# A change to a kernel

A Trainium2 kernel in Tile. Each change is traced through the code before it is run; then its result is given, and at the end why.

## The inputs

From the reference program:

~~~python
D_MODEL = 1024
BATCH = 1
SEQ = 256
DEPTH = 1
ATTN_HEADS = 8
ATTN_HEAD_DIM = 64
ATTN_WIDTH = ATTN_HEADS * ATTN_HEAD_DIM
MOBA_BLOCK = 256
MOBA_TOPK = 3
Q_BLOCK = 128
MLSTM_HEADS = 4
MLSTM_HEAD_DIM = 128
MLSTM_WIDTH = MLSTM_HEADS * MLSTM_HEAD_DIM
MLSTM_CHUNK = 128
CONV_K = 4
SPLIT_SIZES = (ATTN_WIDTH, ATTN_WIDTH, ATTN_WIDTH,
               MLSTM_WIDTH, MLSTM_WIDTH, MLSTM_WIDTH, MLSTM_WIDTH,
               MLSTM_HEADS, MLSTM_HEADS,
               D_MODEL, D_MODEL)
IN_WIDTH = sum(SPLIT_SIZES)
N_GROUPS = 4
EXPERTS_PER_GROUP = 8
N_EXPERTS = N_GROUPS * EXPERTS_PER_GROUP
TOPK_IN_GROUP = 2
EXPERT_FF = 512
ROW_BLOCK = 256
PLE_DIM = 256
EPS = 1e-6
kernel_name = "hybrid_moba_mlstm_hmoe_block"
~~~

The reference program's inputs, by name, type and shape:

~~~text
x: float32 [1, 256, 1024]
p: float32 [1, 1, 256, 256]
mix_norm_g: float32 [1, 1024]
w_in: float32 [1, 1024, 5640]
b_gate: float32 [1, 2048]
conv_w: float32 [1, 4, 1024]
conv_b: float32 [1, 1024]
mlstm_if_b: float32 [1, 8]
mlstm_norm_g: float32 [1, 512]
w_up_attn: float32 [1, 512, 1024]
w_up_mlstm: float32 [1, 512, 1024]
w_out: float32 [1, 1024, 1024]
ffn_norm_g: float32 [1, 1024]
router_group_w: float32 [1, 1024, 4]
router_group_b: float32 [1, 4]
router_expert_w: float32 [1, 1024, 32]
router_expert_b: float32 [1, 32]
expert_w_gate: float32 [1, 32, 1024, 512]
expert_w_up: float32 [1, 32, 1024, 512]
expert_w_down: float32 [1, 32, 512, 1024]
ple_norm_g: float32 [1, 1024]
w_ple_gate: float32 [1, 1024, 1024]
w_ple_proj: float32 [1, 256, 1024]
final_norm_g: float32 [1024]
~~~

## The kernel

This version passes the check below. Parts that the changes do not touch are left out, as marked.

~~~python
from contextlib import ExitStack
import concourse.bass as bass
import concourse.tile as tile
from concourse import mybir
from concourse.bass import ds
from concourse._compat import with_exitstack
F32 = mybir.dt.float32
F32R = mybir.dt.float32r
BF16 = mybir.dt.bfloat16
I32 = mybir.dt.int32
U32 = mybir.dt.uint32
AF = mybir.ActivationFunctionType
OP = mybir.AluOpType
AX = mybir.AxisListType
PSUM = bass.MemoryType.PSUM
P = 128
T = 256
NB = 2
D = 1024
KD = 8
HA, DA = 8, 64
HM, DM = 4, 128
NE, NG, EG = 32, 4, 8
FF = 512
EPS = 1e-6
CAP = 32
QUAD = 4
NQ = NE // QUAD
ESTR = 256
NITEM = 16
NEG = -1.0e30
NRING = 10
LOOP_AT = 3
IN_OFF = dict(aq=0, ak=512, av=1024, mq=1536, mk=2048, mv=2560, mo=3072, mi=3584, mf=3588,
              ga=3592, gm=4616)
@with_exitstack
def layer(ctx: ExitStack, tc: tile.TileContext, A, dbg=None):
    nc = tc.nc
    mm = nc.tensor.matmul
    const = ctx.enter_context(tc.tile_pool(name="const", bufs=1))
    keep = ctx.enter_context(tc.tile_pool(name="keep", bufs=1))
    ring = ctx.enter_context(tc.tile_pool(name="ring", bufs=NRING))
    small = ctx.enter_context(tc.tile_pool(name="small", bufs=2))
    front = ExitStack()
    fc = front.enter_context(tc.tile_pool(name="fc", bufs=1))
    def slot(shape, dt=F32, name="wt"):
        return ring.tile(shape, dt, name=name, tag="ring")
    h = keep.tile([P, NB, D], F32, name="h")
    y = keep.tile([P, NB, D], F32, name="y")
    x_v = A["x"].rearrange("o (b p) d -> p (o b) d", p=P)
    g1r = fc.tile([KD, P], F32, name="g1r")
# ... lines 52 to 54 left out
    rows = fc.tile([76, P], F32, name="rows")
# ... lines 56 to 69 left out
    wif = fc.tile([P, KD, 8], F32, name="wif")
    w_in = A["w_in"].rearrange("o d n -> (o d) n")
    ifb = fc.tile([36, 1], F32, name="ifb")
    def load_if():
        nc.sync.dma_start(out=wif, in_=w_in[:, 3584:3592].rearrange("(k p) n -> p k n", p=P))
        ifb_v = A["mlstm_if_b"].rearrange("o n -> n o")
        nc.sync.dma_start(out=ifb[0:4], in_=ifb_v[0:4])
        nc.sync.dma_start(out=ifb[32:36], in_=ifb_v[4:8])
    wr = fc.tile([P, KD, 8 + NE], F32, name="wr")
    rb = fc.tile([P, 8 + NE], F32, name="rb")
    nc.gpsimd.memset(wr[:, :, NG:8], 0.0)
    nc.gpsimd.memset(rb[:, NG:8], -3.0e38)
    def load_router():
        nc.sync.dma_start(out=wr[:, :, 0:NG],
                            in_=A["router_group_w"].rearrange("o (k p) n -> p (o k) n", p=P))
        nc.sync.dma_start(out=wr[:, :, 8:],
                            in_=A["router_expert_w"].rearrange("o (k p) n -> p (o k) n", p=P))
        nc.sync.dma_start(out=rb[:, 0:NG], in_=A["router_group_b"].to_broadcast([P, NG]))
        nc.sync.dma_start(out=rb[:, 8:], in_=A["router_expert_b"].to_broadcast([P, NE]))
    def load_cols(src, c0, first=False):
        t = slot([P, KD, 512])
        v = src[:, c0:c0 + 512].rearrange("(k p) n -> p k n", p=P)
        if first:
            for f in range(4):
                nc.sync.dma_start(out=t[:, :, f * P:(f + 1) * P], in_=v[:, :, f * P:(f + 1) * P])
            return t
        for q in range(2):
            nc.sync.dma_start(out=t[:, 4 * q:4 * q + 4], in_=v[:, 4 * q:4 * q + 4])
        return t
    def load_rows(src, k0):
        t = slot([P, 4, D])
        v = src[k0 * P:(k0 + 4) * P].rearrange("(k p) n -> p k n", p=P)
        for q in range(2):
            nc.sync.dma_start(out=t[:, 2 * q:2 * q + 2], in_=v[:, 2 * q:2 * q + 2])
        return t
    ident = const.tile([P, P], F32, name="ident")
# ... lines 106 to 108 left out
    mhalf = const.tile([P, 8], F32, name="mhalf")
    nc.gpsimd.memset(mhalf, -0.5)
    XT = slot([P, 2, KD, T], F32R, name="XT")
    nc.gpsimd.memset(XT[:, 0, 0, 0:2].bitcast(F32), 0.0)
    x_hi, x_lo = XT[:, 0], XT[:, 1]
    RW = slot([P, 4096], F32, name="RW")
    raw = RW[:, 0:8 * (T + 3)].rearrange("p (f t) -> p f t", f=8)
    nc.gpsimd.memset(raw[:, :, 0:3], 0.0)
    QK = slot([P, 2, 8, T], F32, name="QK")
    nc.gpsimd.memset(QK[:, 0, 0, 0:1], 0.0)
    aqk, qkc = QK[:, 0], QK[:, 1]
    VV = slot([P, 4096], F32, name="VV")
    av = VV[:, 0:1024].rearrange("p (b n) -> p b n", b=NB)
# ... lines 122 to 130 left out
    YS = slot([P, 2, 2, 4, T], F32R, name="YS")
    nc.gpsimd.memset(YS[:, 0, 0, 0, 0:2].bitcast(F32), 0.0)
    ya_hi, ya_lo, ym_hi, ym_lo = YS[:, 0, 0], YS[:, 0, 1], YS[:, 1, 0], YS[:, 1, 1]
    GT = slot([P, 2, 8, T], F32, name="GT")
# ... lines 135 to 146 left out
    MT = slot([P, 2, KD, T], F32R, name="MT")
    nc.gpsimd.memset(MT[:, 0, 0, 0:2].bitcast(F32), 0.0)
    m_hi, m_lo = MT[:, 0], MT[:, 1]
    identb = const.tile([P, P], BF16, name="identb")
    nc.gpsimd.tensor_copy(out=identb, in_=ident)
    mneg = fc.tile([P, P], BF16, name="mneg")
# ... lines 153 to 155 left out
    mpos = fc.tile([P, P], BF16, name="mpos")
# ... lines 157 to 159 left out
    lower = const.tile([P, P], BF16, name="lower")
# ... lines 161 to 163 left out
    onesb = const.tile([P, P], BF16, name="onesb")
    nc.gpsimd.memset(onesb, 1.0)
    iota_e = const.tile([P, NE], F32, name="iota_e")
    nc.gpsimd.iota(iota_e, pattern=[[1, NE]], base=0, channel_multiplier=0,
                   allow_small_or_imprecise_dtypes=True)
    ones_e = const.tile([P, NE], F32, name="ones_e")
    nc.gpsimd.memset(ones_e, 1.0)
    slot_code = const.tile([P, QUAD, CAP], F32, name="slot_code")
    nc.gpsimd.iota(slot_code, pattern=[[ESTR, QUAD], [1, CAP]], base=0, channel_multiplier=0,
                   allow_small_or_imprecise_dtypes=True)
    ones4 = fc.tile([HM, T], F32, name="ones4")
    nc.gpsimd.memset(ones4, 1.0)
    def rstd_of(out, ss, n, width):
        nc.vector.tensor_scalar(out, ss, 1.0 / n, EPS, op0=OP.mult, op1=OP.add)
        nc.gpsimd.tensor_tensor(out, out, mhalf[:, 0:width], op=OP.pow)
    psf = front.enter_context(tc.tile_pool(name="psf", bufs=2, space=PSUM))
    stage = front.enter_context(tc.tile_pool(name="stage", bufs=3))
    wk = front.enter_context(tc.tile_pool(name="wk", bufs=2))
    def split(dst_hi, dst_lo, src, scale=None):
        if scale is None:
            ins = nc.scalar.activation(dst_hi, src, AF.Copy)
            nc.vector.tensor_tensor(dst_lo, src, dst_hi.bitcast(F32), op=OP.subtract)
        else:
            ins = nc.scalar.activation(dst_hi, src, AF.Copy, scale=scale)
            nc.vector.scalar_tensor_tensor(dst_lo, src, scale, dst_hi.bitcast(F32),
                                           op0=OP.mult, op1=OP.subtract)
        return ins
    pg1 = psf.tile([P, 512], F32, name="pg1", tag="tp")
    nc.tensor.transpose(pg1[:, 0:KD], g1r, ident[0:KD, 0:KD])
    g1c = fc.tile([P, KD], F32, name="g1c")
    nc.vector.tensor_copy(out=g1c, in_=pg1[:, 0:KD])
    cols = const.tile([P, 76], F32, name="cols")
    bgh = fc.tile([P, 16], F32, name="bgh")
    def col(nm, i):
        return cols[:, col_of[nm] + i:col_of[nm] + i + 1]
    def load_columns():
        pcol = psf.tile([P, 512], F32, name="pcol", tag="tp")
        nc.tensor.transpose(pcol[:, 0:76], rows, ident[0:76, 0:76])
        nc.vector.tensor_copy(out=cols, in_=pcol[:, 0:76])
        nc.vector.tensor_scalar(bgh, cols[:, col_of["bg"]:col_of["bg"] + 16], 0.5, None, op0=OP.mult)
    for k in range(0, KD, 2):
        pt = psf.tile([P, 2, T], F32, name="pt", tag="tp")
        for kk in range(2):
            for b in range(NB):
                nc.tensor.transpose(pt[:, kk, b * P:(b + 1) * P], h[:, b, (k + kk) * P:(k + kk + 1) * P], ident)
        for kk in range(2):
            last = split(x_hi[:, k + kk], x_lo[:, k + kk], pt[:, kk], scale=g1c[:, k + kk:k + kk + 1])
    ss = small.tile([P, 8], F32, name="ss")
    r1 = small.tile([P, 8], F32, name="r1", bufs=1)
    for b in range(NB):
        sq = nc.scalar.activation(y[:, b], h[:, b], AF.Square, accum_out=ss[:, b:b + 1])
        tc.add_manual_dep(sq.ins, last.ins.name, mybir.DependencyInfo(
# ... lines 216 to 219 left out
    prt = psf.tile([P, 512], F32, name="prt", tag="tp")
    for b in range(NB):
        nc.tensor.transpose(prt[:, b * P:(b + 1) * P], r1[:, b:b + 1].to_broadcast([P, P]), ident)
    rT = fc.tile([P, T], F32, name="rT")
    nc.vector.tensor_copy(out=rT, in_=prt[:, 0:T])
    def proj_T(wt, kn, nf, ahi, alo, out):
        for f in range(0, nf):
            for k4 in range(0, kn, 4):
                whi = stage.tile([P, 4, P], F32R, name="whi", tag="whi")
                wlo = stage.tile([P, 4, P], F32R, name="wlo", tag="wlo")
                split(whi, wlo, wt(k4, f))
                for kk in range(4):
                    k = k4 + kk
                    mm(out[:, f], whi[:, kk], ahi[:, k], start=(k == 0), stop=False)
                    mm(out[:, f], whi[:, kk], alo[:, k], start=False, stop=False)
                    mm(out[:, f], wlo[:, kk], ahi[:, k], start=False, stop=(k == kn - 1))
    def proj_N(wt, ahi, alo, outs):
        for k in range(KD):
            whi = stage.tile([P, 512], F32R, name="whi", tag="whi")
            wlo = stage.tile([P, 512], F32R, name="wlo", tag="wlo")
            split(whi, wlo, wt[:, k])
            for b in range(NB):
                bs = slice(b * P, (b + 1) * P)
                mm(outs[b], ahi[:, k, bs], whi, start=(k == 0), stop=False)
                mm(outs[b], ahi[:, k, bs], wlo, start=False, stop=False)
                mm(outs[b], alo[:, k, bs], whi, start=False, stop=(k == KD - 1))
    def chunk_T(wt, evac):
        for half in range(2):
            po = psf.tile([P, 2, T], F32, name="po", tag="po", bufs=3)
            proj_T(lambda k, f: wt[:, k:k + 4, half * 256 + f * P:half * 256 + f * P + P], KD, 2, x_hi, x_lo, po)
            evac(2 * half, po)
    rT2 = rT[:, None, :].to_broadcast([P, 2, T])
    for ci, nm in enumerate(("mq", "mk")):
        def evac(f, po, ci=ci):
            i0 = ci * 4 + f
            nc.vector.tensor_tensor(raw[:, i0:i0 + 2, 3:], po, rT2, op=OP.mult)
        chunk_T(wts[nm], evac)
    def conv(i):
        acc = wk.tile([P, T], F32, name="acc", tag="pr")
        nc.scalar.activation(acc, raw[:, i, 0:T], AF.Identity, scale=col("cw", i), bias=col("cb", i))
        for c in range(1, 4):
            nc.vector.scalar_tensor_tensor(acc, raw[:, i, c:c + T], col("cw", 8 * c + i), acc,
                                           op0=OP.mult, op1=OP.add)
        nc.scalar.activation(qkc[:, i], acc, AF.Tanh, scale=0.5)
        nc.vector.scalar_tensor_tensor(qkc[:, i], qkc[:, i], 1.0, acc, op0=OP.add, op1=OP.mult)
    def evac_q(f, po):
        nc.vector.tensor_tensor(aqk[:, f:f + 2], po, rT2, op=OP.mult)
    def evac_k(f, po):
        nc.vector.tensor_tensor(aqk[:, 4 + f:4 + f + 2], po, rT2, op=OP.mult)
    amc = fc.tile([P, NB, 2, HM], F32, name="amc")
    def if_gates():
# ... lines 271 to 274 left out
        pif = psf.tile([P, 2, T], F32, name="pif", tag="po", bufs=3)
# ... lines 276 to 285 left out
        nc.scalar.activation(t0, t0, AF.Exp, scale=-1.0)
        nc.scalar.activation(t0, t0, AF.Ln, bias=1.0)
# ... lines 288 to 293 left out
        pam = psf.tile([P, 512], F32, name="pam", tag="tp")
# ... lines 295 to 300 left out
    def token_proj(nm):
        outs = [psf.tile([P, 512], F32, name="po", tag="po", bufs=3) for _ in range(NB)]
        proj_N(wts[nm], x_hi, x_lo, outs)
        for b in range(NB):
            if nm == "av":
                nc.scalar.activation(av[:, b], outs[b], AF.Copy, scale=r1[:, b:b + 1])
            elif nm == "mv":
                nc.scalar.activation(mva[:, b, :, 0:DM], outs[b].rearrange("p (h d) -> p h d", h=HM), AF.Copy,
                                     scale=r1[:, b:b + 1])
            else:
                nc.scalar.activation(smo[:, b], outs[b], AF.Tanh, scale=r1[:, 2 + b:3 + b])
                nc.gpsimd.tensor_scalar(smo[:, b], smo[:, b], 1.0, 1.0, op0=OP.mult, op1=OP.add)
    def attention(hp):
        pyy = psf.tile([P, 512], F32, name="pyy", tag="at", bufs=3)
        for s in range(2):
            rs_ = slice(64 * s, 64 * s + 64)
            pa = psf.tile([P, 512], F32, name="pa", tag="at", bufs=3)
            for b in range(NB):
                c = slice(0, 128) if b == 0 else slice(128, 384)
                dg = slice(0, 128) if b == 0 else slice(256, 384)
                mm(pa[:, c], aqk[rs_, hp, b * P:(b + 1) * P], aqk[rs_, 4 + hp, 0:P * (b + 1)],
                   start=True, stop=False)
                mm(pa[:, dg], identb, mneg, start=False, stop=True)
            st = small.tile([P, 8], F32, name="st", tag="st")
            nc.vector.tensor_reduce(st[:, 0:1], pa[:, 0:128], axis=AX.X, op=OP.max)
            nc.vector.tensor_reduce(st[:, 1:2], pa[:, 128:384], axis=AX.X, op=OP.max)
            nc.vector.tensor_scalar(st[:, 0:2], st[:, 0:2], -(DA ** -0.5), None, op0=OP.mult)
            pr = wk.tile([P, 384], F32, name="pr", tag="pr")
            nc.scalar.activation(pr[:, 0:128], pa[:, 0:128], AF.Exp, bias=st[:, 0:1], scale=DA ** -0.5,
                                 accum_out=st[:, 2:3])
            nc.scalar.activation(pr[:, 128:384], pa[:, 128:384], AF.Exp, bias=st[:, 1:2], scale=DA ** -0.5,
                                 accum_out=st[:, 3:4])
            nc.vector.reciprocal(st[:, 4:6], st[:, 2:4])
            nc.vector.tensor_scalar(pr[:, 0:128], pr[:, 0:128], st[:, 4:5], None, op0=OP.mult)
            nc.vector.tensor_scalar(pr[:, 128:384], pr[:, 128:384], st[:, 5:6], None, op0=OP.mult)
            ptp = psf.tile([P, 512], F32, name="ptp", tag="tp")
            for j in range(3):
                nc.tensor.transpose(ptp[:, j * P:(j + 1) * P], pr[:, j * P:(j + 1) * P], ident)
            prT = wk.tile([P, 384], F32, name="prT", tag="prT")
            nc.vector.tensor_copy(out=prT, in_=ptp[:, 0:384])
            hd = 2 * hp + s
            mm(pyy[rs_, 0:T], av[:, 0, hd * DA:(hd + 1) * DA], prT[:, 0:T], start=True, stop=False,
               skip_group_check=True)
            mm(pyy[rs_, P:T], av[:, 1, hd * DA:(hd + 1) * DA], prT[:, T:384], start=False, stop=True,
               skip_group_check=True)
        split(ya_hi[:, hp], ya_lo[:, hp], pyy[:, 0:T])
    ssm = small.tile([P, NB, HM], F32, name="ssm")
    def mlstm(hd):
        pE = psf.tile([P, 512], F32, name="pE", tag="at", bufs=3)
        row = ident[0:HM, hd:hd + 1].to_broadcast([HM, P])
        mm(pE[:, 0:T], row, Mx, start=True, stop=False)
        mm(pE[:, 0:P], identb, mpos, start=False, stop=True)
        mm(pE[:, T:384], row, Mx[:, P:T], start=True, stop=False)
        mm(pE[:, T:384], identb, mpos, start=False, stop=True)
        E = wk.tile([P, 384], F32, name="E", tag="pr")
        nc.scalar.activation(E[:, 0:T], pE[:, 0:T], AF.Exp, bias=amc[:, 0, 0, hd:hd + 1], scale=-1.0)
        nc.scalar.activation(E[:, T:384], pE[:, T:384], AF.Exp, bias=amc[:, 1, 0, hd:hd + 1], scale=-1.0)
        pS = psf.tile([P, 512], F32, name="pS", tag="at", bufs=3)
        mm(pS[:, 0:T], qkc[:, 4 + hd, 0:P], qkc[:, hd], start=True, stop=True)
        mm(pS[:, T:384], qkc[:, 4 + hd, P:T], qkc[:, hd, P:T], start=True, stop=True)
        WT = wk.tile([P, 384], F32, name="WT", tag="prT")
        nc.vector.scalar_tensor_tensor(WT, pS[:, 0:384], 0.25 * DM ** -0.5, E, op0=OP.mult, op1=OP.mult)
        pN = psf.tile([P, NB, 256], F32, name="pN", tag="tp")
        mm(pN[:, 0, 0:DM + 1], WT[:, 0:P], mva[:, 0, hd, 0:DM + 1], start=True, stop=True)
        mm(pN[:, 1, 0:DM + 1], WT[:, P:T], mva[:, 0, hd, 0:DM + 1], start=True, stop=False)
        mm(pN[:, 1, 0:DM + 1], WT[:, T:384], mva[:, 1, hd, 0:DM + 1], start=False, stop=True)
        dn = small.tile([P, 2, NB], F32, name="dn", tag="dn")
        nc.vector.tensor_copy(out=dn[:, 0], in_=pN[:, :, DM])
        nc.vector.scalar_tensor_tensor(dn[:, 1], dn[:, 0], -1.0, dn[:, 0], op0=OP.mult, op1=OP.max)
        nc.vector.tensor_tensor(dn[:, 1], dn[:, 1], amc[:, :, 1, hd], op=OP.max)
        nc.vector.reciprocal(dn[:, 0], dn[:, 1])
        sl = slice(hd * DM, (hd + 1) * DM)
        for b in range(NB):
            nc.vector.scalar_tensor_tensor(smo[:, b, sl], pN[:, b, 0:DM], dn[:, 0, b:b + 1], smo[:, b, sl],
                                           op0=OP.mult, op1=OP.mult)
            sq = wk.tile([P, DM], F32, name="sq", tag="pr")
            nc.scalar.activation(sq, smo[:, b, sl], AF.Square, accum_out=ssm[:, b, hd:hd + 1])
    def mlstm_norm():
        rm = small.tile([P, NB, HM], F32, name="rm")
        rstd_of(rm.rearrange("p b h -> p (b h)"), ssm.rearrange("p b h -> p (b h)"), 4 * DM, 8)
        for hd in range(HM):
            for b in range(NB):
                sl = slice(hd * DM, (hd + 1) * DM)
                nc.vector.tensor_scalar(smo[:, b, sl], smo[:, b, sl], rm[:, b, hd:hd + 1], 0.5,
                                        op0=OP.mult, op1=OP.mult)
            pt = psf.tile([P, 512], F32, name="pt", tag="tp")
            for b in range(NB):
                nc.tensor.transpose(pt[:, b * P:(b + 1) * P], smo[:, b, hd * DM:(hd + 1) * DM], ident)
            split(ym_hi[:, hd], ym_lo[:, hd], pt[:, 0:T], scale=col("gml", hd))
    def gate_chunk(gi, c):
        def evac(f, po):
            i = c * 4 + f
            nc.vector.tensor_tensor(GT[:, gi, i:i + 2], po, rT2, op=OP.mult)
            for ff in range(2):
                nc.scalar.activation(GT[:, gi, i + ff], GT[:, gi, i + ff], AF.Tanh, scale=0.5,
                                     bias=bgh[:, gi * 8 + i + ff:gi * 8 + i + ff + 1])
        chunk_T(wts[("ga", "gm")[gi], c], evac)
# ... lines 398 to 422 left out
    for f in range(0, KD, 2):
        pA = psf.tile([P, 2, T], F32, name="po", tag="po", bufs=3)
        wt, c0 = wup[f // 4], (f % 4) * P
        proj_T(lambda k, ff: wt[:, 0, 0:4, c0 + ff * P:c0 + ff * P + P], 4, 2, ya_hi, ya_lo, pA)
        pM = psf.tile([P, 2, T], F32, name="po", tag="po", bufs=3)
        proj_T(lambda k, ff: wt[:, 1, 0:4, c0 + ff * P:c0 + ff * P + P], 4, 2, ym_hi, ym_lo, pM)
        mg = wk.tile([P, 2, T], F32, name="mg", tag="pr")
        mg2 = wk.tile([P, 2, T], F32, name="mg2", tag="prT")
# ... lines 431 to 434 left out
    ss2 = small.tile([P, NB, 2], F32, name="ss2", bufs=1)
    r2 = small.tile([P, NB], F32, name="r2", bufs=1)
    NL = 8 + NE
    plg = [psf.tile([P, 512], F32, name="plg", tag="at", bufs=3) for _ in range(NB)]
    for c in range(2):
        outs = [psf.tile([P, 512], F32, name="po", tag="po", bufs=3) for _ in range(NB)]
        proj_N(wout[c], m_hi, m_lo, outs)
        for b in range(NB):
            hs = h[:, b, c * 512:(c + 1) * 512]
            nc.vector.tensor_tensor(hs, outs[b], hs, op=OP.add)
            nc.scalar.activation(y[:, b, c * 512:(c + 1) * 512], hs, AF.Square, accum_out=ss2[:, b, c:c + 1])
        for k in range(4 * c, 4 * c + 4, 2):
            pt = psf.tile([P, 2, T], F32, name="pt", tag="tp")
# ... lines 448 to 450 left out
            hg = wk.tile([P, 2, T], F32, name="hg", tag="pr")
            for kk in range(2):
                nc.vector.tensor_scalar(hg[:, kk], pt[:, kk], col("g2", k + kk), None, op0=OP.mult)
            for kk in range(2):
                for b in range(NB):
                    mm(plg[b][:, 0:NL], hg[:, kk, b * P:(b + 1) * P], wr[:, k + kk],
                       start=(k + kk == 0), stop=(k + kk == KD - 1))
    nc.vector.tensor_tensor(r2, ss2[:, :, 0], ss2[:, :, 1], op=OP.add)
    rstd_of(r2, r2, D, NB)
    lg = keep.tile([P, NB, NL], F32, name="lg")
    gt = small.tile([P, NB, 8], F32, name="gt", bufs=1)
    gi_ = small.tile([P, NB, 8], U32, name="gi_", bufs=1)
    gf = small.tile([P, NB], F32, name="gf", bufs=1)
# ... lines 464 to 470 left out
    oh = small.tile([P, NB, NG], F32, name="oh", bufs=1)
    nc.vector.tensor_tensor(oh, iota_e[:, None, 0:NG].to_broadcast([P, NB, NG]),
                            gf[:, :, None].to_broadcast([P, NB, NG]), op=OP.is_equal)
    eg = small.tile([P, NB, NG, EG], F32, name="eg", bufs=1)
    nc.vector.tensor_tensor(eg, lg[:, :, 8:].rearrange("p b (g e) -> p b g e", g=NG),
                            oh[:, :, :, None].to_broadcast([P, NB, NG, EG]), op=OP.mult)
    es = small.tile([P, NB, EG], F32, name="es", bufs=1)
    nc.vector.tensor_reduce(es, eg.rearrange("p b g e -> p b e g"), axis=AX.X, op=OP.add)
    et = small.tile([P, NB, 8], F32, name="et", bufs=1)
    ei = small.tile([P, NB, 8], U32, name="ei", bufs=1)
# ... lines 481 to 484 left out
    ef = small.tile([P, 2, NB], F32, name="ef", bufs=1)
    nc.vector.tensor_copy(out=ef, in_=ei[:, :, 0:2].rearrange("p b k -> p k b"))
    eid = keep.tile([P, 2, NB], F32, name="eid")
    nc.vector.scalar_tensor_tensor(eid, gf[:, None, :].to_broadcast([P, 2, NB]), float(EG), ef,
                                   op0=OP.mult, op1=OP.add)
    sk = small.tile([P, 2 * NB, NE], F32, name="sk", bufs=1)
# ... lines 491 to 493 left out
    selb = keep.tile([P, NB, NE], BF16, name="selb")
    nc.vector.tensor_tensor(selb, sk[:, 0:NB], sk[:, NB:], op=OP.add)
    prk = psf.tile([P, 512], F32, name="prk", tag="tp")
# ... lines 497 to 499 left out
    pos = keep.tile([P, 2, NB], F32, name="pos")
# ... lines 501 to 505 left out
    wgt = keep.tile([P, 2, NB], F32, name="wgt")
    ng = small.tile([P, 2, NB], F32, name="ng", bufs=1)
    ge = small.tile([P, NG], F32, name="ge")
    gs = small.tile([P, 2, NB], F32, name="gs", bufs=1)
# ... lines 510 to 512 left out
    for b in range(NB):
        nc.scalar.activation(ge, lg[:, b, 0:NG], AF.Exp, bias=ng[:, 0, b:b + 1], accum_out=gs[:, 0, b:b + 1])
        nc.scalar.activation(wgt[:, 1, b:b + 1], et[:, b, 1:2], AF.Exp, bias=ng[:, 1, b:b + 1])
    nc.vector.scalar_tensor_tensor(gs[:, 0], wgt[:, 1], 1.0, gs[:, 0], op0=OP.add, op1=OP.mult)
    nc.vector.reciprocal(gs[:, 1], gs[:, 0])
    nc.vector.tensor_tensor(wgt, wgt, gs[:, None, 1].to_broadcast([P, 2, NB]), op=OP.mult)
    front.close()
    moe = ExitStack()
    psm = moe.enter_context(tc.tile_pool(name="psm", bufs=1, space=PSUM))
    mo = moe.enter_context(tc.tile_pool(name="mo", bufs=2))
# ... lines 523 to 525 left out
    def load_expert(e):
        gu = []
        for q in range(2):
            t = slot([P, 2, 4, 512])
            nc.sync.dma_start(out=t[:, 0], in_=wg_v[e][:, 4 * q:4 * q + 4])
            nc.sync.dma_start(out=t[:, 1], in_=wu_v[e][:, 4 * q:4 * q + 4])
            gu.append(t)
        dn = slot([P, 4, D])
        for q in range(2):
            nc.sync.dma_start(out=dn[:, 2 * q:2 * q + 2], in_=wd_v[e][:, 2 * q:2 * q + 2])
        return [gu[k // 4][:, :, k % 4] for k in range(KD)], [dn[:, j] for j in range(4)]
    g2k = cols[:, col_of["g2"]:col_of["g2"] + KD]
    def dispatch(off, code, n):
        po = mo.tile([P, 2, NB], F32, name="po_")
        nc.vector.tensor_scalar(po, pos, off, None, op0=OP.subtract)
        oneh = mo.tile([P, 2, NB, n], F32, name="oneh", tag="oneh", bufs=1)
        for k in range(2):
            for b in range(NB):
                nc.vector.tensor_scalar(oneh[:, k, b], code, po[:, k, b:b + 1], r2[:, b:b + 1],
                                        op0=OP.is_equal, op1=OP.mult)
        og = mo.tile([P, NB, n], F32, name="og", bufs=1)
        nc.vector.tensor_tensor(og, oneh[:, 0], oneh[:, 1], op=OP.add)
        xe = mo.tile([P, KD, n], F32, name="xe", bufs=1)
        for k4 in range(0, KD, 4):
            px = psm.tile([P, 4, n], F32, name="px", tag="px", bufs=1)
            for k in range(4):
                kc = (k4 + k) * P
                for b in range(NB):
                    mm(px[:, k], h[:, b, kc:kc + P], og[:, b], start=(b == 0), stop=(b == NB - 1))
            nc.vector.tensor_tensor(xe[:, k4:k4 + 4], px, g2k[:, k4:k4 + 4, None].to_broadcast([P, 4, n]),
                                    op=OP.mult)
        dw2 = mo.tile([P, 2, NB, n], F32, name="dw2", tag="oneh", bufs=1)
        for k in range(2):
            for b in range(NB):
                nc.vector.tensor_scalar(dw2[:, k, b], code, po[:, k, b:b + 1], wgt[:, k, b:b + 1],
                                        op0=OP.is_equal, op1=OP.mult)
        dw = mo.tile([P, NB, n], F32, name="dw", bufs=1)
        nc.vector.tensor_tensor(dw, dw2[:, 0], dw2[:, 1], op=OP.add)
        pt = psm.tile([P, NB, P], F32, name="pdw", tag="tp", bufs=2)
        for b in range(NB):
            nc.tensor.transpose(pt[0:n, b], dw[:, b], ident)
        dwT = mo.tile([P, NB, P], F32, name="dwT")
        nc.scalar.activation(dwT[0:n], pt[0:n], AF.Copy)
        return dwT, xe
    def expert(wts, xe, i, eo, row):
        gu, dn = wts
        pg = psm.tile([P, 2, P], F32, name="pg", tag="pg", bufs=2)
        for k in range(KD):
            for j in range(4):
                mm(pg[32 * j:32 * j + 32], xe[:, k, 32 * i:32 * i + 32], gu[k][:, :, j * P:(j + 1) * P],
                   start=(k == 0), stop=(k == KD - 1))
        sg = mo.tile([P, P], F32, name="sg")
        nc.scalar.activation(sg, pg[:, 0], AF.Silu)
        hid = mo.tile([P, P], F32, name="hid")
        nc.vector.tensor_tensor(hid, sg, pg[:, 1], op=OP.mult)
        pt = psm.tile([P, P], F32, name="pht", tag="tp", bufs=2)
        nc.tensor.transpose(pt, hid, ident)
        hT = mo.tile([P, P], F32, name="hT")
        nc.vector.tensor_copy(out=hT, in_=pt)
        pd = psm.tile([P, 256], F32, name="pd", tag="pd", bufs=1)
        for j in range(4):
            for c in range(4):
                mm(pd[32 * c:32 * c + 32], hT[:, 32 * j:32 * j + 32], dn[j][:, c * 256:(c + 1) * 256],
                   start=(j == 0), stop=(j == 3))
        for c in range(4):
            dst = eo[row:row + 32, c * 256:(c + 1) * 256]
            if c % 2:
                nc.vector.tensor_copy(out=dst, in_=pd[32 * c:32 * c + 32])
            else:
                nc.scalar.activation(dst, pd[32 * c:32 * c + 32], AF.Copy)
    def combine(dwT, eo, n, base):
        for b in range(NB):
            for c in range(2):
                ps = psm.tile([P, 512], F32, name="ps", tag="ps", bufs=2)
                mm(ps, dwT[0:n, b], eo[0:n, c * 512:(c + 1) * 512], start=True, stop=True)
                cs = slice(c * 512, (c + 1) * 512)
                nc.vector.tensor_tensor(y[:, b, cs], ps, base[:, b, cs], op=OP.add)
    code = slot_code.rearrange("p a b -> p (a b)")
    def overflow():
        prk = psm.tile([P, 512], F32, name="prk2", tag="tp", bufs=2)
        mm(prk[:, 0:NE], onesb, selb[:, 0], start=True, stop=False)
        mm(prk[:, 0:NE], onesb, selb[:, 1], start=False, stop=True)
        cnt = small.tile([P, NE], F32, name="cnt", bufs=1)
        nc.vector.tensor_copy(out=cnt, in_=prk[:, 0:NE])
        iota_i = small.tile([P, NITEM], F32, name="iota_i", bufs=1)
        nc.gpsimd.iota(iota_i, pattern=[[1, NITEM]], base=0, channel_multiplier=0,
                       allow_small_or_imprecise_dtypes=True)
        nblk = small.tile([P, NE], F32, name="nblk", bufs=1)
        nc.vector.tensor_scalar(nblk, cnt, float(CAP), None, op0=OP.is_gt)
        for i in range(2, T // CAP):
            nc.vector.scalar_tensor_tensor(nblk, cnt, float(CAP * i), nblk, op0=OP.is_gt, op1=OP.add)
        incl = small.tile([P, NE], F32, name="incl", bufs=1)
        nc.vector.tensor_tensor_scan(incl, ones_e, nblk, 0.0, op0=OP.mult, op1=OP.add)
        le = mo.tile([P, NITEM, NE], F32, name="le", tag="oneh", bufs=1)
        nc.vector.tensor_tensor(le, incl[:, None, :].to_broadcast([P, NITEM, NE]),
                                iota_i[:, :, None].to_broadcast([P, NITEM, NE]), op=OP.is_le)
        it_e = small.tile([P, NITEM], F32, name="it_e", bufs=1)
        nc.vector.tensor_reduce(it_e, le, axis=AX.X, op=OP.add)
        nc.vector.tensor_tensor(le, le, incl[:, None, :].to_broadcast([P, NITEM, NE]), op=OP.mult)
        it_b = small.tile([P, NITEM], F32, name="it_b", bufs=1)
        nc.vector.tensor_reduce(it_b, le, axis=AX.X, op=OP.max)
        nc.vector.tensor_tensor(it_b, iota_i, it_b, op=OP.subtract)
        nc.vector.tensor_scalar(it_b, it_b, float(CAP), float(CAP), op0=OP.mult, op1=OP.add)
        nc.vector.scalar_tensor_tensor(it_b, it_e, float(ESTR), it_b, op0=OP.mult, op1=OP.add)
        it_ei = small.tile([1, NITEM], I32, name="it_ei", bufs=1)
        nc.vector.tensor_scalar(it_ei, it_e[0:1], float(NE - 1), None, op0=OP.min)
        n_it = small.tile([1, 1], I32, name="n_it", bufs=1)
        nc.vector.tensor_copy(out=n_it, in_=incl[0:1, NE - 1:NE])
        n_rv = nc.values_load(n_it[0:1, 0:1], min_val=0, max_val=NITEM,
                              skip_runtime_bounds_check_because="number of blocks by construction")
        with tc.For_i(0, n_rv, 1):
            e_rv = nc.values_load(it_ei[0:1, 0:1], engines=[mybir.EngineType.SP], min_val=0, max_val=NE - 1,
                                  skip_runtime_bounds_check_because="clamped")
            gu, dn = [], []
            for k in range(KD):
                t = mo.tile([P, 2, 512], F32, name="ov", tag="ov")
                for a, src in enumerate((wg_v, wu_v)):
                    nc.sync.dma_start(out=t[:, a], in_=src[ds(e_rv, 1)].rearrange("e p k n -> p (e k) n")[:, k])
                gu.append(t)
            for j in range(4):
                t = mo.tile([P, D], F32, name="ov", tag="ov")
                nc.sync.dma_start(out=t, in_=wd_v[ds(e_rv, 1)].rearrange("e p k n -> p (e k) n")[:, j])
                dn.append(t)
            dwT, xe = dispatch(it_b[:, 0:1], code[:, 0:CAP], CAP)
            eo = mo.tile([P, D], F32, name="eo", bufs=1)
            expert((gu, dn), xe, 0, eo, 0)
            combine(dwT, eo, CAP, y)
            sh = small.tile([P, NITEM], F32, name="sh", bufs=1)
            nc.vector.tensor_copy(out=sh[:, 0:NITEM - 1], in_=it_b[:, 1:])
            nc.vector.tensor_copy(out=it_b[:, 0:NITEM - 1], in_=sh[:, 0:NITEM - 1])
            shi = small.tile([1, NITEM], I32, name="shi", bufs=1)
            nc.vector.tensor_copy(out=shi[:, 0:NITEM - 1], in_=it_ei[:, 1:])
            nc.vector.tensor_copy(out=it_ei[:, 0:NITEM - 1], in_=shi[:, 0:NITEM - 1])
    def embed():
        wpp = slot([P, 2, D], name="wpp")
        nc.sync.dma_start(out=wpp, in_=A["w_ple_proj"].rearrange("o (k p) n -> p (o k) n", p=P))
        ES = slot([P, 4096], name="ES")
        pin = ES[:, 0:512].rearrange("p (b n) -> p b n", b=NB)
        pT = ES[:, 512:1024].rearrange("p (k t) -> p k t", k=2)
        pe = ES[:, 1024:3072].rearrange("p (b n) -> p b n", b=NB)
        gfin = ES[:, 3072:4096]
        nc.sync.dma_start(out=pin, in_=A["p"].rearrange("l o (b p) d -> p (l o b) d", p=P))
        nc.sync.dma_start(out=gfin, in_=A["final_norm_g"].rearrange("(o d) -> o d", o=1).to_broadcast([P, D]))
        pp = psm.tile([P, 2, T], F32, name="pp", tag="tp", bufs=2)
        for k in range(2):
            for b in range(NB):
                nc.tensor.transpose(pp[:, k, b * P:(b + 1) * P], pin[:, b, k * P:(k + 1) * P], ident)
        nc.scalar.activation(pT, pp, AF.Copy)
        for b in range(NB):
            for c in range(2):
                ps = psm.tile([P, 512], F32, name="ps", tag="ps", bufs=2)
                for k in range(2):
                    mm(ps, pT[:, k, b * P:(b + 1) * P], wpp[:, k, c * 512:(c + 1) * 512],
                       start=(k == 0), stop=(k == 1))
                nc.scalar.activation(pe[:, b, c * 512:(c + 1) * 512], ps, AF.Copy, scale=0.5)
        return pe, gfin
    def gate_weights():
        wpg = A["w_ple_gate"].rearrange("o d n -> (o d) n")
        out = []
        for q in range(2):
            wt = load_rows(wpg, 4 * q)
            hi = slot([P, 4, D], F32R, name="ghi")
            lo = slot([P, 4, D], F32R, name="glo")
            for k in range(4):
                split(hi[:, k], lo[:, k], wt[:, k])
            out.append((hi, lo))
        return out
    for q in range(NQ):
        dwT, xe = dispatch(float(q * QUAD * ESTR), code, P)
        eo = mo.tile([P, D], F32, name="eo", bufs=1)
        for i in range(QUAD):
            wt = load_expert(q * QUAD + i)
            expert(wt, xe, i, eo, 32 * i)
        combine(dwT, eo, P, h if q == 0 else y)
        if q == LOOP_AT:
            overflow()
    pe, gfin = embed()
    gw = gate_weights()
    moe.close()
    tl = ctx.enter_context(tc.tile_pool(name="tl", bufs=2))
    pst = ctx.enter_context(tc.tile_pool(name="pst", bufs=2, space=PSUM))
    ss3 = small.tile([P, 8], F32, name="ss3", bufs=1)
    r3 = small.tile([P, 8], F32, name="r3", bufs=1)
    HT = slot([P, 2, KD, T], F32R, name="HT")
    for b in range(NB):
        for k in range(0, KD, 4):
            pt = pst.tile([P, 4, P], F32, name="pt", tag="tp")
            for kk in range(4):
                nc.tensor.transpose(pt[:, kk], y[:, b, (k + kk) * P:(k + kk + 1) * P], ident)
            for kk in range(4):
                split(HT[:, 0, k + kk, b * P:(b + 1) * P], HT[:, 1, k + kk, b * P:(b + 1) * P], pt[:, kk],
                      scale=col("g3", k + kk))
    for b in range(NB):
        scr = tl.tile([P, D], F32, name="scr", tag="scr")
        nc.scalar.activation(scr, y[:, b], AF.Square, accum_out=ss3[:, b:b + 1])
    rstd_of(r3[:, 0:NB], ss3[:, 0:NB], D, NB)
    nc.vector.tensor_scalar(r3[:, 0:NB], r3[:, 0:NB], 0.5, None, op0=OP.mult)
    out_v = A["out"].rearrange("o (b p) d -> p (o b) d", p=P)
    for b in range(NB):
        bs = slice(b * P, (b + 1) * P)
        for c in range(2):
            cs = slice(c * 512, (c + 1) * 512)
            ps = pst.tile([P, 512], F32, name="ps", tag="ps", bufs=4)
            for k in range(KD):
                hi, lo = gw[k // 4]
                mm(ps, HT[:, 0, k, bs], hi[:, k % 4, cs], start=(k == 0), stop=False)
                mm(ps, HT[:, 0, k, bs], lo[:, k % 4, cs], start=False, stop=False)
                mm(ps, HT[:, 1, k, bs], hi[:, k % 4, cs], start=False, stop=(k == KD - 1))
            sg = tl.tile([P, 512], F32, name="sg3")
            nc.scalar.activation(sg, ps, AF.Tanh, scale=r3[:, b:b + 1])
            nc.vector.scalar_tensor_tensor(sg, sg, 1.0, pe[:, b, cs], op0=OP.add, op1=OP.mult)
            nc.vector.tensor_tensor(y[:, b, cs], y[:, b, cs], sg, op=OP.add)
            nc.scalar.activation(sg, y[:, b, cs], AF.Square, accum_out=ss3[:, 2 + 2 * b + c:3 + 2 * b + c])
        nc.vector.tensor_tensor(r3[:, 2 + b:3 + b], ss3[:, 2 + 2 * b:3 + 2 * b], ss3[:, 3 + 2 * b:4 + 2 * b], op=OP.add)
        rstd_of(r3[:, 2 + b:3 + b], r3[:, 2 + b:3 + b], D, 1)
        for c in range(2):
            cs = slice(c * 512, (c + 1) * 512)
            nc.vector.scalar_tensor_tensor(y[:, b, cs], y[:, b, cs], r3[:, 2 + b:3 + b], gfin[:, cs],
                                           op0=OP.mult, op1=OP.mult)
            nc.sync.dma_start(out=out_v[:, b, cs], in_=y[:, b, cs])
_INS = ["x", "p", "mix_norm_g", "w_in", "b_gate", "conv_w", "conv_b", "mlstm_if_b", "mlstm_norm_g",
        "w_up_attn", "w_up_mlstm", "w_out", "ffn_norm_g", "router_group_w", "router_group_b",
        "router_expert_w", "router_expert_b", "expert_w_gate", "expert_w_up", "expert_w_down",
        "ple_norm_g", "w_ple_gate", "w_ple_proj", "final_norm_g"]
def kernel(**inputs):
# ... lines 751 to 755 left out
    for name in _INS:
        a = _np.ascontiguousarray(inputs[name])
        arrays[f"in_{name}"] = a
        A[name] = nc.dram_tensor(f"in_{name}", a.shape, mybir.dt.from_np(a.dtype), kind="ExternalInput").ap()
    A["out"] = nc.dram_tensor("out", (1, T, D), F32, kind="ExternalOutput").ap()
# ... lines 761 to 765 left out
~~~

## The check

Each version is built for the chip and then run in the instruction-level simulator with its race detector on. The run must end, and the outputs must be finite and agree with the reference within bounds. A version can fail by a data race, a semaphore race, a deadlock, NaN or inf, wrong values, a read of memory that it has not written, or a refusal by the build. The simulator fills memory that was never written with NaN and refuses most reads of bytes that still belong to an earlier tile. Tile gives a tile its slot at its first write; tiles of one tag take their slots in the order in which the code first writes them, while other ready work may be reordered; a deadlock over slots is found when the kernel is built. The race detector takes semaphore waits and drains, with what follows from them, as order. Queue order serves between TensorE's matmuls and transposes, except in the row-tile case below; on another engine it does not order a compute instruction's write after an earlier compute instruction's read, whatever the distance. It also counts as data races, when nothing orders them, two engines on one PSUM bank and 32-partition quadrant, reads included; two matmuls from different row tiles of one tiling mode into one bank and quadrant; and two Pool instructions in which different Q7 cores both read or both write the same 16 partitions, the cores being counted from each operand's start partition. A wait on an engine's compute instruction covers its earlier compute instructions. Most reads of SBUF or PSUM bytes last written under another tensor's name are refused, padding included.

## Change 1, to the kernel above

~~~diff
--- before.py
+++ after.py
@@ -29,6 +29,7 @@
 ESTR = 256
 NITEM = 16
 NEG = -1.0e30
+NWARM = 34
 NRING = 10
 LOOP_AT = 3
 IN_OFF = dict(aq=0, ak=512, av=1024, mq=1536, mk=2048, mv=2560, mo=3072, mi=3584, mf=3588,
@@ -311,24 +312,26 @@
                 nc.scalar.activation(smo[:, b], outs[b], AF.Tanh, scale=r1[:, 2 + b:3 + b])
                 nc.gpsimd.tensor_scalar(smo[:, b], smo[:, b], 1.0, 1.0, op0=OP.mult, op1=OP.add)
     def attention(hp):
-        pyy = psf.tile([P, 512], F32, name="pyy", tag="at", bufs=3)
+        halves = [slice(0, 64), slice(64, 128)]
+        pa = [psf.tile([P, 512], F32, name="pa", tag="at", bufs=3) for _ in range(2)]
+        for b in range(NB):
+            c = slice(0, 128) if b == 0 else slice(128, 384)
+            dg = slice(0, 128) if b == 0 else slice(256, 384)
+            for s in range(2):
+                mm(pa[s][:, c], aqk[halves[s], hp, b * P:(b + 1) * P], aqk[halves[s], 4 + hp, 0:P * (b + 1)],
+                   start=True, stop=False)
+            for s in range(2):
+                mm(pa[s][:, dg], identb, mneg, start=False, stop=True)
+        prT = []
         for s in range(2):
-            rs_ = slice(64 * s, 64 * s + 64)
-            pa = psf.tile([P, 512], F32, name="pa", tag="at", bufs=3)
-            for b in range(NB):
-                c = slice(0, 128) if b == 0 else slice(128, 384)
-                dg = slice(0, 128) if b == 0 else slice(256, 384)
-                mm(pa[:, c], aqk[rs_, hp, b * P:(b + 1) * P], aqk[rs_, 4 + hp, 0:P * (b + 1)],
-                   start=True, stop=False)
-                mm(pa[:, dg], identb, mneg, start=False, stop=True)
             st = small.tile([P, 8], F32, name="st", tag="st")
-            nc.vector.tensor_reduce(st[:, 0:1], pa[:, 0:128], axis=AX.X, op=OP.max)
-            nc.vector.tensor_reduce(st[:, 1:2], pa[:, 128:384], axis=AX.X, op=OP.max)
+            nc.vector.tensor_reduce(st[:, 0:1], pa[s][:, 0:128], axis=AX.X, op=OP.max)
+            nc.vector.tensor_reduce(st[:, 1:2], pa[s][:, 128:384], axis=AX.X, op=OP.max)
             nc.vector.tensor_scalar(st[:, 0:2], st[:, 0:2], -(DA ** -0.5), None, op0=OP.mult)
             pr = wk.tile([P, 384], F32, name="pr", tag="pr")
-            nc.scalar.activation(pr[:, 0:128], pa[:, 0:128], AF.Exp, bias=st[:, 0:1], scale=DA ** -0.5,
+            nc.scalar.activation(pr[:, 0:128], pa[s][:, 0:128], AF.Exp, bias=st[:, 0:1], scale=DA ** -0.5,
                                  accum_out=st[:, 2:3])
-            nc.scalar.activation(pr[:, 128:384], pa[:, 128:384], AF.Exp, bias=st[:, 1:2], scale=DA ** -0.5,
+            nc.scalar.activation(pr[:, 128:384], pa[s][:, 128:384], AF.Exp, bias=st[:, 1:2], scale=DA ** -0.5,
                                  accum_out=st[:, 3:4])
             nc.vector.reciprocal(st[:, 4:6], st[:, 2:4])
             nc.vector.tensor_scalar(pr[:, 0:128], pr[:, 0:128], st[:, 4:5], None, op0=OP.mult)
@@ -336,13 +339,15 @@
             ptp = psf.tile([P, 512], F32, name="ptp", tag="tp")
             for j in range(3):
                 nc.tensor.transpose(ptp[:, j * P:(j + 1) * P], pr[:, j * P:(j + 1) * P], ident)
-            prT = wk.tile([P, 384], F32, name="prT", tag="prT")
-            nc.vector.tensor_copy(out=prT, in_=ptp[:, 0:384])
-            hd = 2 * hp + s
-            mm(pyy[rs_, 0:T], av[:, 0, hd * DA:(hd + 1) * DA], prT[:, 0:T], start=True, stop=False,
-               skip_group_check=True)
-            mm(pyy[rs_, P:T], av[:, 1, hd * DA:(hd + 1) * DA], prT[:, T:384], start=False, stop=True,
-               skip_group_check=True)
+            prT.append(wk.tile([P, 384], F32, name="prT", tag="prT"))
+            nc.vector.tensor_copy(out=prT[s], in_=ptp[:, 0:384])
+        pyy = psf.tile([P, 512], F32, name="pyy", tag="at", bufs=3)
+        for j in range(2):
+            for s in range(2):
+                hd = 2 * hp + s
+                mm(pyy[halves[s], P * j:T], av[:, j, hd * DA:(hd + 1) * DA],
+                   prT[s][:, 0:T] if j == 0 else prT[s][:, T:384], start=(j == 0), stop=(j == 1),
+                   skip_group_check=True)
         split(ya_hi[:, hp], ya_lo[:, hp], pyy[:, 0:T])
     ssm = small.tile([P, NB, HM], F32, name="ssm")
     def mlstm(hd):
@@ -442,7 +447,8 @@
         for b in range(NB):
             hs = h[:, b, c * 512:(c + 1) * 512]
             nc.vector.tensor_tensor(hs, outs[b], hs, op=OP.add)
-            nc.scalar.activation(y[:, b, c * 512:(c + 1) * 512], hs, AF.Square, accum_out=ss2[:, b, c:c + 1])
+            nc.scalar.activation(y[:, b, c * 512:(c + 1) * 512], hs, AF.Square, scale=D ** -0.5,
+                                 accum_out=ss2[:, b, c:c + 1])
         for k in range(4 * c, 4 * c + 4, 2):
             pt = psf.tile([P, 2, T], F32, name="pt", tag="tp")
             for b in range(NB):
@@ -455,8 +461,10 @@
                 for b in range(NB):
                     mm(plg[b][:, 0:NL], hg[:, kk, b * P:(b + 1) * P], wr[:, k + kk],
                        start=(k + kk == 0), stop=(k + kk == KD - 1))
-    nc.vector.tensor_tensor(r2, ss2[:, :, 0], ss2[:, :, 1], op=OP.add)
-    rstd_of(r2, r2, D, NB)
+    nc.vector.scalar_tensor_tensor(r2, ss2[:, :, 0], EPS, ss2[:, :, 1], op0=OP.add, op1=OP.add)
+    nc.gpsimd.tensor_tensor(r2, r2, mhalf[:, 0:NB], op=OP.pow)
+    for b in range(NB):
+        nc.scalar.activation(y[:, b], h[:, b], AF.Copy, scale=r2[:, b:b + 1])
     lg = keep.tile([P, NB, NL], F32, name="lg")
     gt = small.tile([P, NB, 8], F32, name="gt", bufs=1)
     gi_ = small.tile([P, NB, 8], U32, name="gi_", bufs=1)
@@ -516,6 +524,11 @@
     nc.vector.scalar_tensor_tensor(gs[:, 0], wgt[:, 1], 1.0, gs[:, 0], op0=OP.add, op1=OP.mult)
     nc.vector.reciprocal(gs[:, 1], gs[:, 0])
     nc.vector.tensor_tensor(wgt, wgt, gs[:, None, 1].to_broadcast([P, 2, NB]), op=OP.mult)
+    pw = psf.tile([P, 512], F32, name="pw", tag="po", bufs=3)
+    wz = wk.tile([P, 512], BF16, name="wz", tag="pr")
+    nc.gpsimd.memset(wz, 0.0)
+    for _ in range(NWARM):
+        mm(pw, identb, wz, start=True, stop=True)
     front.close()
     moe = ExitStack()
     psm = moe.enter_context(tc.tile_pool(name="psm", bufs=1, space=PSUM))
@@ -538,29 +551,26 @@
     def dispatch(off, code, n):
         po = mo.tile([P, 2, NB], F32, name="po_")
         nc.vector.tensor_scalar(po, pos, off, None, op0=OP.subtract)
-        oneh = mo.tile([P, 2, NB, n], F32, name="oneh", tag="oneh", bufs=1)
-        for k in range(2):
-            for b in range(NB):
-                nc.vector.tensor_scalar(oneh[:, k, b], code, po[:, k, b:b + 1], r2[:, b:b + 1],
-                                        op0=OP.is_equal, op1=OP.mult)
+        eq = mo.tile([P, 2 * NB, n], F32, name="eq", tag="oneh", bufs=1)
+        nc.vector.tensor_tensor(eq, code[:, None, :].to_broadcast([P, 2 * NB, n]),
+                                po.rearrange("p k b -> p (k b)")[:, :, None].to_broadcast([P, 2 * NB, n]),
+                                op=OP.is_equal)
         og = mo.tile([P, NB, n], F32, name="og", bufs=1)
-        nc.vector.tensor_tensor(og, oneh[:, 0], oneh[:, 1], op=OP.add)
+        nc.vector.tensor_tensor(og, eq[:, 0:NB], eq[:, NB:], op=OP.add)
         xe = mo.tile([P, KD, n], F32, name="xe", bufs=1)
         for k4 in range(0, KD, 4):
             px = psm.tile([P, 4, n], F32, name="px", tag="px", bufs=1)
             for k in range(4):
                 kc = (k4 + k) * P
                 for b in range(NB):
-                    mm(px[:, k], h[:, b, kc:kc + P], og[:, b], start=(b == 0), stop=(b == NB - 1))
+                    mm(px[:, k], y[:, b, kc:kc + P], og[:, b], start=(b == 0), stop=(b == NB - 1))
             nc.vector.tensor_tensor(xe[:, k4:k4 + 4], px, g2k[:, k4:k4 + 4, None].to_broadcast([P, 4, n]),
                                     op=OP.mult)
-        dw2 = mo.tile([P, 2, NB, n], F32, name="dw2", tag="oneh", bufs=1)
-        for k in range(2):
-            for b in range(NB):
-                nc.vector.tensor_scalar(dw2[:, k, b], code, po[:, k, b:b + 1], wgt[:, k, b:b + 1],
-                                        op0=OP.is_equal, op1=OP.mult)
         dw = mo.tile([P, NB, n], F32, name="dw", bufs=1)
-        nc.vector.tensor_tensor(dw, dw2[:, 0], dw2[:, 1], op=OP.add)
+        for b in range(NB):
+            nc.vector.tensor_scalar(dw[:, b], eq[:, b], wgt[:, 0, b:b + 1], None, op0=OP.mult)
+            nc.vector.scalar_tensor_tensor(dw[:, b], eq[:, NB + b], wgt[:, 1, b:b + 1], dw[:, b],
+                                           op0=OP.mult, op1=OP.add)
         pt = psm.tile([P, NB, P], F32, name="pdw", tag="tp", bufs=2)
         for b in range(NB):
             nc.tensor.transpose(pt[0:n, b], dw[:, b], ident)
@@ -593,13 +603,13 @@
                 nc.vector.tensor_copy(out=dst, in_=pd[32 * c:32 * c + 32])
             else:
                 nc.scalar.activation(dst, pd[32 * c:32 * c + 32], AF.Copy)
-    def combine(dwT, eo, n, base):
+    def combine(dwT, eo, n):
         for b in range(NB):
             for c in range(2):
                 ps = psm.tile([P, 512], F32, name="ps", tag="ps", bufs=2)
                 mm(ps, dwT[0:n, b], eo[0:n, c * 512:(c + 1) * 512], start=True, stop=True)
                 cs = slice(c * 512, (c + 1) * 512)
-                nc.vector.tensor_tensor(y[:, b, cs], ps, base[:, b, cs], op=OP.add)
+                nc.vector.tensor_tensor(h[:, b, cs], ps, h[:, b, cs], op=OP.add)
     code = slot_code.rearrange("p a b -> p (a b)")
     def overflow():
         prk = psm.tile([P, 512], F32, name="prk2", tag="tp", bufs=2)
@@ -649,7 +659,7 @@
             dwT, xe = dispatch(it_b[:, 0:1], code[:, 0:CAP], CAP)
             eo = mo.tile([P, D], F32, name="eo", bufs=1)
             expert((gu, dn), xe, 0, eo, 0)
-            combine(dwT, eo, CAP, y)
+            combine(dwT, eo, CAP)
             sh = small.tile([P, NITEM], F32, name="sh", bufs=1)
             nc.vector.tensor_copy(out=sh[:, 0:NITEM - 1], in_=it_b[:, 1:])
             nc.vector.tensor_copy(out=it_b[:, 0:NITEM - 1], in_=sh[:, 0:NITEM - 1])
@@ -687,7 +697,7 @@
             hi = slot([P, 4, D], F32R, name="ghi")
             lo = slot([P, 4, D], F32R, name="glo")
             for k in range(4):
-                split(hi[:, k], lo[:, k], wt[:, k])
+                split(hi[:, k], lo[:, k], wt[:, k], scale=col("g3", 4 * q + k))
             out.append((hi, lo))
         return out
     for q in range(NQ):
@@ -696,52 +706,63 @@
         for i in range(QUAD):
             wt = load_expert(q * QUAD + i)
             expert(wt, xe, i, eo, 32 * i)
-        combine(dwT, eo, P, h if q == 0 else y)
+        combine(dwT, eo, P)
         if q == LOOP_AT:
             overflow()
     pe, gfin = embed()
+    HT = slot([P, 2, KD, T], F32R, name="HT")
+    for k in range(0, KD, 4):
+        for b in range(NB):
+            bs = slice(b * P, (b + 1) * P)
+            pt = psm.tile([P, 4, P], F32, name="pt", tag="tp", bufs=2)
+            for kk in range(4):
+                nc.tensor.transpose(pt[:, kk], h[:, b, (k + kk) * P:(k + kk + 1) * P], ident)
+            last = split(HT[:, 0, k:k + 4, bs], HT[:, 1, k:k + 4, bs], pt)
     gw = gate_weights()
     moe.close()
     tl = ctx.enter_context(tc.tile_pool(name="tl", bufs=2))
-    pst = ctx.enter_context(tc.tile_pool(name="pst", bufs=2, space=PSUM))
+    pst = ctx.enter_context(tc.tile_pool(name="pst", bufs=1, space=PSUM))
     ss3 = small.tile([P, 8], F32, name="ss3", bufs=1)
     r3 = small.tile([P, 8], F32, name="r3", bufs=1)
-    HT = slot([P, 2, KD, T], F32R, name="HT")
-    for b in range(NB):
-        for k in range(0, KD, 4):
-            pt = pst.tile([P, 4, P], F32, name="pt", tag="tp")
-            for kk in range(4):
-                nc.tensor.transpose(pt[:, kk], y[:, b, (k + kk) * P:(k + kk + 1) * P], ident)
-            for kk in range(4):
-                split(HT[:, 0, k + kk, b * P:(b + 1) * P], HT[:, 1, k + kk, b * P:(b + 1) * P], pt[:, kk],
-                      scale=col("g3", k + kk))
-    for b in range(NB):
-        scr = tl.tile([P, D], F32, name="scr", tag="scr")
-        nc.scalar.activation(scr, y[:, b], AF.Square, accum_out=ss3[:, b:b + 1])
+    for b in range(NB):
+        sq = nc.scalar.activation(y[:, b], h[:, b], AF.Square, accum_out=ss3[:, b:b + 1])
+        tc.add_manual_dep(sq.ins, last.ins.name, mybir.DependencyInfo(
+            mybir.DependencyClass.NoSync, mybir.DependencyReason.DATA), reason="after the splits")
     rstd_of(r3[:, 0:NB], ss3[:, 0:NB], D, NB)
     nc.vector.tensor_scalar(r3[:, 0:NB], r3[:, 0:NB], 0.5, None, op0=OP.mult)
     out_v = A["out"].rearrange("o (b p) d -> p (o b) d", p=P)
-    for b in range(NB):
-        bs = slice(b * P, (b + 1) * P)
+    pg = [[pst.tile([P, 512], F32, name=f"pg{b}{c}") for c in range(2)] for b in range(NB)]
+    for q in range(2):
+        hi, lo = gw[q]
+        for b in range(NB):
+            bs = slice(b * P, (b + 1) * P)
+            for c in range(2):
+                cs = slice(c * 512, (c + 1) * 512)
+                for kk in range(4):
+                    k = 4 * q + kk
+                    mm(pg[b][c], HT[:, 0, k, bs], hi[:, kk, cs], start=(k == 0), stop=False)
+                    mm(pg[b][c], HT[:, 0, k, bs], lo[:, kk, cs], start=False, stop=False)
+                    mm(pg[b][c], HT[:, 1, k, bs], hi[:, kk, cs], start=False, stop=(k == KD - 1))
+    for b in range(NB):
         for c in range(2):
             cs = slice(c * 512, (c + 1) * 512)
-            ps = pst.tile([P, 512], F32, name="ps", tag="ps", bufs=4)
-            for k in range(KD):
-                hi, lo = gw[k // 4]
-                mm(ps, HT[:, 0, k, bs], hi[:, k % 4, cs], start=(k == 0), stop=False)
-                mm(ps, HT[:, 0, k, bs], lo[:, k % 4, cs], start=False, stop=False)
-                mm(ps, HT[:, 1, k, bs], hi[:, k % 4, cs], start=False, stop=(k == KD - 1))
             sg = tl.tile([P, 512], F32, name="sg3")
-            nc.scalar.activation(sg, ps, AF.Tanh, scale=r3[:, b:b + 1])
+            nc.scalar.activation(sg, pg[b][c], AF.Tanh, scale=r3[:, b:b + 1])
             nc.vector.scalar_tensor_tensor(sg, sg, 1.0, pe[:, b, cs], op0=OP.add, op1=OP.mult)
-            nc.vector.tensor_tensor(y[:, b, cs], y[:, b, cs], sg, op=OP.add)
-            nc.scalar.activation(sg, y[:, b, cs], AF.Square, accum_out=ss3[:, 2 + 2 * b + c:3 + 2 * b + c])
-        nc.vector.tensor_tensor(r3[:, 2 + b:3 + b], ss3[:, 2 + 2 * b:3 + 2 * b], ss3[:, 3 + 2 * b:4 + 2 * b], op=OP.add)
-        rstd_of(r3[:, 2 + b:3 + b], r3[:, 2 + b:3 + b], D, 1)
+            nc.vector.tensor_tensor(h[:, b, cs], h[:, b, cs], sg, op=OP.add)
+            nc.scalar.activation(sg, h[:, b, cs], AF.Square, scale=D ** -0.5,
+                                 accum_out=ss3[:, 2 + 2 * b + c:3 + 2 * b + c])
+        rb_ = r3[:, 2 + b:3 + b]
+        nc.vector.scalar_tensor_tensor(rb_, ss3[:, 2 + 2 * b:3 + 2 * b], EPS, ss3[:, 3 + 2 * b:4 + 2 * b],
+                                       op0=OP.add, op1=OP.add)
+        nc.gpsimd.tensor_tensor(rb_, rb_, mhalf[:, 0:1], op=OP.pow)
         for c in range(2):
             cs = slice(c * 512, (c + 1) * 512)
-            nc.vector.scalar_tensor_tensor(y[:, b, cs], y[:, b, cs], r3[:, 2 + b:3 + b], gfin[:, cs],
-                                           op0=OP.mult, op1=OP.mult)
+            nc.vector.tensor_tensor(y[:, b, cs], h[:, b, cs], gfin[:, cs], op=OP.mult)
+            if c:
+                nc.vector.tensor_scalar(y[:, b, cs], y[:, b, cs], rb_, None, op0=OP.mult)
+            else:
+                nc.scalar.activation(y[:, b, cs], y[:, b, cs], AF.Copy, scale=rb_)
             nc.sync.dma_start(out=out_v[:, b, cs], in_=y[:, b, cs])
 _INS = ["x", "p", "mix_norm_g", "w_in", "b_gate", "conv_w", "conv_b", "mlstm_if_b", "mlstm_norm_g",
         "w_up_attn", "w_up_mlstm", "w_out", "ffn_norm_g", "router_group_w", "router_group_b",
~~~

### Trace

1. Hunks in order.
- `NWARM = 34`: count of warm-up matmuls.
- `attention`: both `pa` tiles (tag "at", bufs=3) are written first, `prT` becomes a list of two (wk, bufs=2), and `pyy` moves last.
- The `ss2` Square gains `scale=D ** -0.5`; `r2` is formed by add and `pow`; `y = h * r2`.
- Warm-up: `pw` (tag "po"), `wz` (BF16 [P, 512], tag "pr").
- `dispatch`: one `eq` tile (tag "oneh"), `px` reads `y`, `dw` is built from `eq`.
- `combine` accumulates into `h`; both callers change.
- `gate_weights` scales weights by `col("g3", 4 * q + k)`.
- `HT` is built from `h` before `gate_weights`, through psm tag "tp".
- Tail: four named `pg` tiles in `pst` (bufs=1); the residual is `h`, the output staged in `y`.

2. Slots of "at". First writes run `pa[0]`, `pa[1]`, `pyy`: three tiles, three slots. The `pa` tiles are released after their Exp reads, which do not need `pyy`. A following call's `pa[0]` takes a released slot. `prT` needs two live tiles until the `pyy` matmuls; `wk` has `bufs=2`, so both fit, and the next `prT` or `WT` waits only on those matmuls. Tag "pr": each `pr` is released by its three transposes. Tag "tp": two `ptp` tiles, each freed by its copy. No cycle forms within these lines.

3. Row tiles into one bank? The score matmul for s=0 reads partitions 0:64, for s=1 partitions 64:128: different row tiles of one mode. They write `pa[0]` and `pa[1]`, two live tiles, hence two banks. Across calls, a reused bank could get s=0 after an earlier s=1; slot reuse waits for the earlier tile's release, which follows ScalarE reads that waited on those matmuls. The mask matmuls use `identb` with K=128, a different mode. Closed by the separate tiles.

4. Written-bits in `pa[s]`. The Trainium skill, PSUM page, states that a start matmul clears bits over the whole bank on the quadrants it writes, leaving data. For b=0: start on 0:128, mask adds on 0:128. For b=1: start clears the bank, writes 128:384, mask adds on 256:384. Columns 0:128 are finished and keep their data. Matmuls complete in program order per the TensorE page.

5. Written-bits in `pyy`. Order: (j0,s0) start, partitions 0:64, columns 0:256; (j0,s1) start, partitions 64:128; then (j1,s0), (j1,s1) on columns `P * 1:T` = 128:256. Does the second start wipe the first group? It clears quadrants 2 and 3 only; the first group sits in 0 and 1. Widths: `prT[s][:, T:384]` is 128, matching 128:256. Both are K=128, differing by column tile, and `skip_group_check=True` stays.

6. `r2`. Square of `h * D**-0.5` accumulates h²/1024 per half; `(ss2_0 + EPS) + ss2_1` is mean plus EPS; `pow` with -0.5 on [P, 2] matches `rstd_of`. The Pool op has all operands starting at partition 0. `y[:, b] = h * r2` overwrites scratch squares that nothing reads.

7. `dispatch`. Old `px` was Σ h·(onehot·r2); new is Σ (h·r2)·onehot, equal. Is `y` kept intact through the expert phase? `combine` now writes only `h`, and the next write of `y` is the tail Square. Does anything still need the pre-expert `h`? `dispatch` reads `y`; the old q=0 base was `h`, later `y`, so the accumulated sum is the same. The overflow loop reads `y` and adds into `h` likewise. Index order: `po` is [P, k, b], `(k b)` gives rows k0b0, k0b1, k1b0, k1b1. `eq[:, 0:NB] + eq[:, NB:]` sums over k; `eq[:, b]` pairs with `wgt[:, 0, b]`, `eq[:, NB + b]` with `wgt[:, 1, b]`. Broadcast inputs to `tensor_tensor` are SBUF, both starting at partition 0. Tag "oneh", bufs=1: `eq` 4×128×4 = 2048 B, `le` 16×32×4 = 2048 B. `eq` is released after `dw`, which needs only `wgt` and the single `dw` slot, freed by the previous transposes. `le` is last read before the loop begins.

8. Warm-up. `wz` is 1024 B; tag "pr" already holds `mg` at 2048 B. Pool writes all 512 columns in SBUF before the matmuls read. `pw` takes one bank, 512 fp32 columns, BF16 by BF16, each matmul start and stop. Nothing reads `pw`; its release depends on its writers, and psm tiles that reuse the bank wait for it. Tag "po" slots were freed by the residual adds. `front.close()` follows, so both pools are still open.

9. PSUM totals. psf: tp 2 + po 3 + at 3 = 8, unchanged. psm: px 1, tp 2, pg 2, pd 1, ps 2 = 8; the new `pt` [P, 4, 128] fp32 is 2048 B, the size `pp` already gives "tp". pst: four names at bufs=1, four banks, after `moe.close()`.

10. Ring slots, NRING = 10. Live at the tail: `ES` (until the last `pe`, `gfin` reads), `HT`, `ghi`, `glo` twice = 6, plus `wt` twice and `wpp` = 9. First-write order is `wpp`, `ES`, `HT`, `wt0`, `ghi0`, `glo0`, `wt1`, `ghi1`, `glo1`. `HT`'s first write waits for the last `combine`, which needs only expert weights written earlier in the order. Those then free their slots, so the later tiles can proceed. Nine fit in ten.

11. `HT` coverage. k in {0, 4}, b in {0, 1}: `HT[:, 0, k:k+4, bs]` is [P, 4, 128], same as `pt`; all 8×256 columns of both halves are written. `split` has one PSUM input per instruction; the VectorE subtract needs `dst_hi`, so it follows the ScalarE read of the bank.

12. Moving g3. Old: gate = Σ_d h[d]·g3[d]·W[d]. `load_rows(wpg, 4 * q)` puts row (4q+k)·128+p on partition p; `col("g3", 4q+k)` holds that same feature per partition, as in the old use on transposed `pt`. `cols` lives in `const`. Products agree up to rounding, with hi and lo still split after scaling. The lines filling `col_of` are left out.

13. Manual dependency. `last` is the final `HT` ScalarE copy; the Squares are ScalarE too, and those copies need nothing from the Squares, so no cycle. The edge crosses `moe.close()`, which closes pools, not the context.

14. Gate matmuls. Each `pg[b][c]` has its own bank: start at k=0 (q=0), stop at k=7 (q=1); interleaved starts touch other banks.

15. Final norm. `ss3` columns 2..5 hold h²/1024; `rb_` is `r3[:, 2 + b]`, apart from columns 0:2 that Tanh reads. `y = h * gfin * rb_` equals the old product, and each DMA reads its finished slice.

16. Weighing. No race, slot cycle, unwritten read or changed value came out of the printed lines. The riskiest new access is the interleaved pair of open groups in the `pyy` bank; it is closed by `pyy[halves[s], P * j:T]`, which keeps them in disjoint quadrants. Lesser risks are the write-only `pw` and the strided F32R `split`. The forecast is a pass.

Verdict before the run: it passes the check (chance of passing: 77 in 100).

### Result

The version passed the check.

## Why change 1 passed

A near version produced NaN or inf:

~~~text
NonfiniteError: rT_254 has 128 nan elements, 0.1953125%
~~~

From that version to this one:

~~~diff
--- before.py
+++ after.py
@@ -526,6 +526,8 @@
     nc.vector.tensor_tensor(wgt, wgt, gs[:, None, 1].to_broadcast([P, 2, NB]), op=OP.mult)
     pw = psf.tile([P, 512], F32, name="pw", tag="po", bufs=3)
+    wz = wk.tile([P, 512], BF16, name="wz", tag="pr")
+    nc.gpsimd.memset(wz, 0.0)
     for _ in range(NWARM):
-        mm(pw, identb, rT.bitcast(BF16), start=True, stop=True)
+        mm(pw, identb, wz, start=True, stop=True)
     front.close()
     moe = ExitStack()
~~~

The place that the near version's run exposes is the moving operand of the warm-up matmuls. This version feeds them `wz`, whose 512 BF16 columns are all set by `nc.gpsimd.memset(wz, 0.0)`, so every element read is written and finite.

The near version fed them `rT.bitcast(BF16)`. `rT` is [128, 256] F32, so that view has 128 × 512 = 65536 elements, and 128 / 65536 = 0.1953125%, the share in the message. Against the 32768 F32 elements the share would be 0.390625%, so the count is of the BF16 view.

Half of those elements are the low 16 bits of an F32 value, and such bits can spell a BF16 NaN. `rT` is the transpose of a broadcast `r1` column, so all 128 partitions hold the same row. One such column likely gives the 128 elements; the message does not name the instruction.

The deciding rule comes from the message and the check: NaN met on the way fails the run, although no printed line reads `pw`. The passing kernel also reads `rT`, through `rT2`, but as F32, where the values are finite. The Trainium skill does not say that a NaN operand faults a matmul; the effect on a chip is not run.

The trace in hindsight. Step 8 covered the deciding lines: "Pool writes all 512 columns in SBUF before the matmuls read". It checked coverage, and did not state that zeros keep the BF16 operand finite. Step 16 ranked `pyy` as riskiest and did not list the warm-up operand. The counts hold: 2048 B for `eq` and `le`, 8 banks in `psf` and in `psm`, 9 tail tiles in 10 ring slots. Step 12 rested on the left-out `col_of` lines. Steps 8 and 13 assumed builder behaviour for the write-only `pw` and for the edge across `moe.close()`. The pass settles those and the strided F32R `split` for the build and simulator only.

To carry over. When dummy matmuls are added for warm-up, check the values of their operands under the dtype they are read as: an F32 tile bitcast to BF16 exposes low mantissa bits that can read as NaN, even if the output is never used.
